# A change to a kernel

A Trainium2 kernel in raw Bass. Each change is traced through the code before it is run; then its result is given, and at the end why.

## The inputs

From the reference program:

~~~python
D_MODEL = 1024
BATCH = 1
SEQ = 256
DEPTH = 1
FOURIER_GROUPS = 4
FOURIER_GROUP_DIM = 128
D_FOURIER = FOURIER_GROUPS * FOURIER_GROUP_DIM
D_CONV = D_MODEL
CONV_WIDTH = 3
N_BRANCHES = 2
D_IN_PROJ = D_FOURIER + 3 * D_CONV + N_BRANCHES * D_MODEL
N_EXPERTS = 16
EC_CAPACITY = 2
D_EXPERT = 2048
N_MOD = 6
RMS_EPS = 1e-6
PLE_DIM = 256
EPS = 1e-6
LRU_WIDTH = 1024
LRU_BLOCKS = 8
LRU_BLOCK = LRU_WIDTH // LRU_BLOCKS
LRU_CONV = 4
LRU_C = 8.0
N_HEADS = 8
HEAD_DIM = 128
N_KV_HEADS = 2
GROUP = N_HEADS // N_KV_HEADS
ATTN_WIDTH = N_HEADS * HEAD_DIM
KV_WIDTH = N_KV_HEADS * HEAD_DIM
IDX_HEADS = 8
IDX_DIM = 64
TOPK_MAX = 256
Q_BLOCK = 128
N_BUCKETS = 32
MAX_DISTANCE = 128
D_FF = 3072
FFN_CONV = 3
IN_SPLITS = (LRU_WIDTH, LRU_WIDTH, ATTN_WIDTH, KV_WIDTH, KV_WIDTH,
             IDX_HEADS * IDX_DIM, IDX_DIM, IDX_HEADS, D_MODEL, D_MODEL)
IN_WIDTH = sum(IN_SPLITS)
DEPTH_3 = 2
N_MIXERS = 3
HEAD_DIM_3 = 64
N_HEADS_3 = D_MODEL // HEAD_DIM_3
D_FF_3 = 2816
def setup_inputs(seed=0):
    out = dict(first_inputs(seed))
    for name, value in second_inputs(seed + 1).items():
        if name != "x":
            out[name + "_2"] = value
    for name, value in third_inputs(seed + 2).items():
        if name != "x":
            out[name + "_3"] = value
    return out
def setup_inputs(seed=0):
    import zlib
    import numpy as np
    out = dict(_drawn_inputs(seed))
    spreads = {}
    factors = {'g_norm_mix': 3.415,
     'b_gate': 7.129,
     'g_norm_moe': 4.852,
     'b_router': 8.0,
     'lru_conv_b_2': 3.728,
     'lru_ba_2': 8.0,
     'lru_bx_2': 8.0,
     'q_norm_2': 7.429,
     'k_norm_2': 7.9,
     'ffn_conv_b_2': 8.0,
     'ple_norm_2': 6.779,
     'ffn1_norm_3': 8.0,
     'mix_norm_3': 8.0,
     'ffn2_norm_3': 8.0,
     'nsa_ck_pe_3': 8.0,
     'swa_sinks_3': 166.33,
     'final_norm_3': 186.408,
     'nsa_cv_pe_3': 8.0}
    for name, (base, spread) in spreads.items():
        noise = np.random.default_rng([zlib.crc32(name.encode()), seed]).standard_normal(out[name].shape)
        drawn = base * np.exp(spread * noise) if base else spread * noise
        out[name] = jnp.asarray(drawn.astype(out[name].dtype))
    for name, factor in factors.items():
        out[name] = (out[name] * factor).astype(out[name].dtype)
    return out
~~~

## The kernel

This version passes the check below. Parts that the changes do not touch are left out, as marked.

~~~python
from contextlib import ExitStack
import numpy as np
import concourse.bass as bass
from concourse import mybir
T, D = 256, 1024
P = 128
TT, DC = T // P, D // P
EPS = 1e-6
NEG = -1e30
NE, CAP, DE = 16, 32, 2048
F2, F3 = 3072, 2816
NSLOT, SLAB = 3, 4096
# ... lines 13 to 53 left out
    at, where, cols = 0, {}, []
# ... lines 55 to 76 left out
def row_inputs(v):
# ... lines 78 to 80 left out
    at, where, rows = 0, {}, []
# ... lines 82 to 95 left out
    def add(self, name, kinds, frees=(), times=1, split=0):
        self.split0[name], self.split_body[name] = self.splits, split
        self.splits += split * times
        for k in range(times):
            self.split_end += [self.batches + k * len(kinds) + f + 1 for f in frees[:split]]
        self.batch0[name], self.work0[name], self.slab0[name] = self.batches, self.works, self.slabs
        self.kinds[name], self.times[name] = kinds, times
        self.slab0_body[name] = len(frees)
        for k in range(times):
            self.slab_end += [self.batches + k * len(kinds) + f + 1 for f in frees]
        self.batches += times * len(kinds)
        self.works += times * kinds.count("W")
        self.slabs += times * len(frees)
# ... lines 109 to 112 left out
def nsa_at(m, part, i=0):
# ... lines 114 to 119 left out
def pv2_at(m, part, d=0):
# ... lines 121 to 123 left out
def swa_at(m, part, i=0):
    if part == "scores":
        return swa_at(m - 2, "first")
    if part == "out":
        return swa_at(m + 1, "first") + (0 if m == 7 else 3 if m < 5 else 2)
    if part == "turned":
# ... lines 130 to 136 left out
MOD_COLS = (range(16), range(8, 16), range(8))
MOD_AFTER = {1: 1, 6: 2}
def make_plan():
    p = Plan()
# ... lines 141 to 150 stand in the diff
    p.add("conv_out", "WWWW", [1, 3], split=2)
    p.add("w_o0", "A", [0], split=1)
    p.add("w_o1", "A", [5], split=1)
    p.add("norm1a", "WW")
# ... lines 155 to 157 left out
    p.add("norm1b", "WW")
    p.add("router", "WW")
# ... lines 160 to 163 left out
    p.add("gather0", "WW")
    cells = "A" * 3 + "W"
    one = cells + cells + "W" + "WW" + "WW" + cells + "A"
# ... lines 167 to 222 left out
def network(nc, dram, out, const_at, col_at, row_at):
# ... lines 224 to 229 left out
    def sb(name, shape):
        return ctx.enter_context(nc.sbuf_tensor(name, shape, fp32))
    twins = {}
    def twinned(name, shape):
        with nc.sbuf_tensor(name, shape, fp32) as plain:
            pass
        twins[name] = ctx.enter_context(nc.sbuf_tensor(f"{name}_r", shape, fp32r))
        return plain
    def sem(name):
        return ctx.enter_context(nc.semaphore(name))
# ... lines 240 to 242 left out
    ring = [twinned(f"ring{i}", [P, SLAB]) for i in range(NSLOT)]
    consts = sb("consts", [P, n_const])
    cols = sb("cols", [P, n_col])
    rows = sb("rows", [P, n_row])
    x = sb("x", [P, TT, D])
    XA, A56 = twinned("XA", [P, 4096]), twinned("A56", [P, 4096])
    xn = XA[:, 0:2048].rearrange("p (t d) -> p t d", t=TT)
# ... lines 250 to 252 left out
    HT = twinned("HT", [P, 4096])
    hT = HT[:, 2048:4096].rearrange("p (c t) -> p c t", t=T)
    AB, AC = twinned("AB", [P, 4096]), twinned("AC", [P, 4096])
    A3, A4 = (twinned(f"A{i}", [P, 2048]) for i in (3, 4))
    XB = twinned("XB", [P, 4096])
    A0, mod_acc = XB[:, 0:2048], XB[:, 2048:4096]
    twins["A0"] = twins["XB"][:, 0:2048]
    A = [A0, AC[:, 0:2048], AC[:, 2048:4096], A3, A4, A56[:, 0:2048], A56[:, 2048:4096], HT[:, 0:2048],
# ... lines 261 to 264 left out
    g_w_high = twins["AC"][:, 3584:3968].rearrange("p (k n) -> p k n", n=48)
    g_w_low = twins["w_nsa_gate"]
# ... lines 267 to 270 left out
    ones = sb("ones", [P, P])
    ones_mean = sb("ones_mean", [P, P])
    diag = sb("diag", [P, TT, P])
# ... lines 274 to 280 left out
    def const(name, shape=None, **k):
        at, n = const_at[name]
        v = consts[:, at:at + n]
        return v.rearrange(shape, **k) if shape else v
# ... lines 285 to 287 left out
        at, n = row_at[name]
# ... lines 289 to 294 left out
    ident = const("ident")
# ... lines 296 to 298 left out
    ss, ms, rstd = narrow(2), narrow(2), narrow(2)
    ss4, rstd_half = narrow(4), narrow(2)
    sg4, ms4, rstd4 = narrow(4), narrow(4), narrow(4)
    c_act = narrow(8)
# ... lines 303 to 305 left out
    uf = A[0][:, 0:1024].rearrange("p (t n) -> p t n", t=TT)
    dft_v = A[1][:, :].rearrange("p (g n) -> p g n", g=4)
# ... lines 308 to 354 left out
    h_high, h_low = h_both[:, 0, :, :], h_both[:, 1, :, :]
    u_high, u_low = fm(twins["AB"][:, 0:2048]), fm(twins["AC"][:, 0:2048])
    h2_high, h2_low = fm(twins["AB"][:, 0:2048]), fm(twins["AB"][:, 2048:4096])
    hid_high = twins["A8"][:, 0:1536].rearrange("p (f t) -> p f t", t=T)
    hid_low = twins["A0"][:, 0:1536].rearrange("p (f t) -> p f t", t=T)
    y_high, y_low = (twins["A0"][:, at:at + 1024].rearrange("p (g t) -> p g t", g=4) for at in (0, 1024))
# ... lines 361 to 363 left out
    def halves(name, s):
        pieces = split_areas(name, s)
        if len(pieces) == 1:
            at, area = pieces[0]
            n = area.shape[1] // 2
            pieces = [(at, area[:, 0:n]), (at + n, area[:, n:2 * n])]
        return pieces
# ... lines 371 to 455 left out
    bank_pair = [ctx.enter_context(nc.psum_tensor(f"bank_pair{i}", [P, 1024], fp32)) for i in range(2)]
    bank = [pair[:, at:at + 512] for pair in bank_pair for at in (0, 512)]
    bank += [ctx.enter_context(nc.psum_tensor(f"bank{i}", [P, 512], fp32)) for i in range(4, 8)]
    acc = [[bank[0], bank[1]], [bank[2], bank[3]]]
    products_done = sem("products_done")
    bank_copied = [sem(f"bank_copied{i}") for i in range(4)]
    slab_loaded = [sem(f"slab_loaded{i}") for i in range(NSLOT)]
# ... lines 463 to 468 stand in the diff
    ident_loaded = sem("ident_loaded")
    tables_loaded = sem("tables_loaded")
    fills_done = sem("fills_done")
    own = {"dve": sem("dve_own")}
    def filled(eng, name, i, it=0):
        eng.wait_ge(products_done, plan.done(name, i) + it * len(plan.kinds[name]))
# ... lines 475 to 481 stand in the diff
    def mod_chunk(eng, n):
        eng.wait_ge(mod_loaded[MOD_CELLS[n]], 16 * MOD_CELLS[:n + 1].count(MOD_CELLS[n]))
        return A[MOD_CELLS[n]]
    def work_bank(name, i):
        return bank[4 + plan.work(name, i) % 4]
    def copied(eng, name, i, it=0):
        w = plan.work(name, i)
        eng.wait_ge(bank_copied[w % 4], w // 4 + 1 + it * (plan.kinds[name].count("W") // 4))
    def frees(ins, name, i):
        return ins.then_inc(bank_copied[plan.work(name, i) % 4], 1)
    class Chain:
        def __init__(self, eng, which):
            self.eng, self.sem, self.n, self.off = eng, own[which], 0, 0
        def __call__(self, ins):
            ins.then_inc(self.sem, 1)
            self.n += 1
            self.eng.wait_ge(self.sem, self.n + self.off)
    def wide(a, dim, n):
        shape = list(a.shape)
        assert shape[dim] == 1
        shape[dim] = n
        return a.broadcast_to(shape)
    names = ("c_act_ready", "mod_added", "mod_ready", "x_new", "squares_done", "mean_ready", "rstd_ready",
             "xn_ready", "conv_ready", "z_ready", "logit_ready", "exp_ready", "prob_ready", "mask_ready",
             "zeroed", "sel_ready", "sel_prob_ready", "xe_ready", "w_scaled", "slots_ready", "e_y_ready", "rows_out", "bias_in",
             "lam_exp_in", "lam_exp_out", "sp_ready", "gate_rows", "ua_ready", "tanh_done", "decay_done", "mult_in",
             "mult_out", "scan_done", "lru_ready", "qk_ready", "relu_used", "att_in", "att_exp",
# ... lines 509 to 515 stand in the diff
    N_INPUTS, N_FILLS = 16 * 9, 4
    R_NORMS = [2, 4, 6, 7, 8, 9, 10, 11]
    def x_parts(k, n):
        return 4 * (k - 1) + n if k <= 2 else 8 + 4 * (k - 4) + n
    def squares_upto(k):
        return (2, 6, 14)[k] if k <= 2 else 14 + 4 * (k - 3)
    def norm_no(k):
        return k + 1 if k <= 2 else k
# ... lines 524 to 531 left out
    def cell_ready(eng, i, pair, m=0):
        if m == 1 or m == 2:
            eng.wait_ge(early_loaded[m - 1], 16)
        if m == 1:
            return XB
        eng.wait_ge(cell_loaded[i % NCELL], 48 * pair + 16 * (i // NCELL + 1))
        return cell[i % NCELL]
    dft_seq = const("dft_seq", "p (t n) -> p t n", t=TT)
    block = ctx.enter_context(nc.Block())
    @block.sync
    def _(sp):
        def k_rows(w, c0, n):
            return w[:, c0:c0 + n].rearrange("(k p) n -> p k n", p=P)
        def two_halves(slot, src, n):
            dst = ring[slot][:, 0:8 * n].rearrange("p (k n) -> p k n", k=8)
            return [(dst[:, 4 * a:4 * a + 4, :], src[:, 4 * a:4 * a + 4, :]) for a in range(2)]
        def row_block(slot, w, r0, n):
            dst = ring[slot][:, 0:n * D].rearrange("p (k n) -> p k n", k=n)
# ... lines 550 to 552 left out
        def row_block_at(slot, w, r0, n):
            dst = ring[slot][:, 0:n * D].rearrange("p (k n) -> p k n", k=n)
# ... lines 555 to 557 left out
        def gate_up(slot, w, f0, width):
            dst = ring[slot][:, :].rearrange("p (k n) -> p k n", k=8)
# ... lines 560 to 562 left out
        def load(name, s, halves, it=0, after=None):
# ... lines 564 to 567 left out
            if n >= NSLOT:
                sp.wait_ge(products_done, (plan.slab_end[n - NSLOT] if after is None else after))
            for dst, src in halves:
                sp.dma_start(dst, src).then_inc(slab_loaded[n % NSLOT], 16)
        def slot(name, s):
            return (plan.slab0[name] + s) % NSLOT
        def dense(name, w, n_slabs, c0=0):
            for s in range(n_slabs):
                load(name, s, two_halves(slot(name, s), k_rows(w, c0 + 512 * s, 512), 512))
        def loop(name, slab):
# ... lines 578 to 580 left out
            with sp.Fori(1, plan.times[name]) as it:
                for s in range(body):
                    n = plan.slab0[name] + body + s
                    load(name, s, slab(s, it), after=plan.slab_end[n - NSLOT] + (it - 1) * len(plan.kinds[name]))
        def modulation(*chunks):
            for n in chunks:
                before = [i for i in range(n) if MOD_CELLS[i] == MOD_CELLS[n]]
                if before:
                    sp.wait_ge(S["mod_added"], before[-1] + 1)
                if n == MOD_CELLS.index(1, DC):
                    sp.wait_ge(products_done, plan.done("dft_b", 1))
                g, k = n // DC, n % DC
                sp.dma_start(A[MOD_CELLS[n]][:, :], dram("w_ada")[k * P:(k + 1) * P, 2048 * g:2048 * g + 2048])\
# ... lines 594 to 600 stand in the diff
            modulation(*chunks_after.get(s, ()))
        load("fourier_out", 0, row_block(slot("fourier_out", 0), dram("w_fourier"), 0, 4))
        load("conv_out", 0, two_halves(slot("conv_out", 0), k_rows(dram("w_conv_out"), 0, 512), 512))
        w_gate_e, w_up_e, w_down_e = dram("w_gate_e"), dram("w_up_e"), dram("w_down_e")
        def expert_cell(i, pair, half=False):
            j, e = i % 12, 2 * pair + i // 12
            if j < 8:
                w = w_gate_e if j < 4 else w_up_e
                src = w[bass.ds(e * D + (j % 4) * 256, 256), :]
# ... lines 610 to 613 left out
            sp.dma_start(cell[i % NCELL][:, at:4096], src[:, at:4096]).then_inc(cell_loaded[i % NCELL], 16)
        def early_cells():
            src = w_down_e[NE * DE - DE:NE * DE - DE + 1024, :].rearrange("(c p k) n -> p c (k n)", c=2, p=P)
            sp.wait_ge(products_done, plan.done("maskT", 0))
            sp.dma_start(XB[:, :], src[:, 0, :]).then_inc(early_loaded[0], 16)
            sp.wait_ge(S["gate_rows"], 2)
            sp.dma_start(late_down, src[:, 1, 0:2048]).then_inc(early_loaded[1], 16)
# ... lines 621 to 627 left out
        for i in range(NCELL):
            if i == 0:
                sp.wait_ge(products_done, plan.done("conv_out", 3))
            if i == 1:
                sp.wait_ge(S["z_ready"], 4)
            if i in (3, 5):
                sp.wait_ge(products_done, plan.done("w_o0" if i == 3 else "w_o1b", 0))
            if i == 7:
                sp.wait_ge(products_done, plan.done("router", 1))
            expert_cell(i, 0)
        early_cells()
        for i in range(NCELL, 24):
            sp.wait_ge(products_done, cell_used(i, 0))
            expert_cell(i, 0)
        with sp.Fori(1, NE // 2 - 1) as pair:
            for i in range(24):
                sp.wait_ge(products_done, cell_used(i, pair))
                expert_cell(i, pair)
        last0 = plan.batch0["experts_last"]
        for i in range(24):
            if i == EARLY:
                continue
            sp.wait_ge(products_done, cell_used(i, NE // 2 - 1) if i < NCELL
# ... lines 651 to 715 left out
    def _(pe):
        mm = nc.tensor.matmul
        def open_bank(name, i, it=0):
            w = plan.work(name, i)
            if w >= 4:
                pe.wait_ge(bank_copied[w % 4], w // 4 + it * (plan.kinds[name].count("W") // 4))
            return bank[4 + w % 4]
        def slab(name, s, it=0):
            return loaded(pe, name, s, it)
        def split_slab(name, s, it=0):
# ... lines 726 to 729 left out
            def at(c, n):
                if c >= second and not whole:
                    whole.append(pe.wait_ge(S["low_ready"], 2 * number))
                start, area = [a for a in areas if a[0] <= c][-1]
                return area[:, c - start:c - start + n], low[:, c:c + n]
            return at
        def mm3(out_, lhs, rhs, start, stop):
            mm(out_, lhs[0], rhs[0], start=start, stop=False, skip_group_check=True)
            mm(out_, lhs[0], rhs[1], start=False, stop=False, skip_group_check=True)
            return mm(out_, lhs[1], rhs[0], start=False, stop=stop, skip_group_check=True)
        def h_parts(k, at=0, n=T):
            return h_high[:, k, at:at + n], h_low[:, k, at:at + n]
        def batch(ins):
            ins.then_inc(products_done, 1)
        def all_copied(name, idx):
            for i in idx:
                copied(pe, name, i)
# ... lines 747 to 770 left out
        def fresh(k):
            def parts(c, at=0, n=T):
                if c % 2:
                    copied(pe, NORMS[k], c // 2)
                else:
                    pe.wait_ge(S["low_norm"], 4 * split_norm(k) + c // 2 + 1)
                return h_parts(c, at, n)
            return parts
        def rstd_row(k):
            pe.wait_ge(S["r_diag"], R_NORMS.index(k) + 1)
            mm(bank[0][:, 0:T], ones[:, :], diag[:, :, :].rearrange("p t j -> p (t j)"), start=True, stop=True)\
                .then_inc(S["r_summed"], 1)
        def feature_major(name, b0, s, src, n_k, n_f=4, stride=512, c0=0, ready=None, behind=None,
                          batches=None):
# ... lines 785 to 820 left out
        def to_acc3(name, s, high, low, h=None, ts=range(TT), ready=None):
            w = split_slab(name, s)
            for t in ts:
                tile = slice(t * P, (t + 1) * P)
                for k in range(DC):
                    if ready and t == ts[0]:
                        ready(k)
                    last = mm3(acc[t][s if h is None else h][:, :], (high[:, k, tile], low[:, k, tile]), w(512 * k, 512),
# ... lines 829 to 831 left out
        def modulation_sum(g):
            pe.wait_ge(S["mod_added"], DC * (g + 1))
            b = open_bank(f"mod{g}", 0)
            for j in MOD_COLS[g]:
                chunk = paired_chunk(mod_acc, j) if g else mod_acc[:, j * P:(j + 1) * P]
                last = mm(b[:, j:j + 1], chunk, ones[:, 0:1], start=True, stop=True)
            batch(last)
# ... lines 839 to 871 stand in the diff
        feature_major3("fourier_out", 0, 0, lambda k: (y_high[:, k, :], y_low[:, k, :]), 4, n_f=8, stride=D)
        pe.wait_ge(S["conv_ready"], 1)
        for s in range(2):
# ... lines 875 to 884 left out
        for k in range(DC):
            last = mm(b[:, 0:NE], ones[:, :], w_shifted[:, k, :], start=(k == 0), stop=(k == DC - 1))
# ... lines 887 to 908 left out
        pe.wait_ge(S["xT_first"], 2)
# ... lines 910 to 915 left out
        pe.wait_ge(S["squares_done"], squares_upto(1))
# ... lines 917 to 1015 left out
        def h2_parts(k, at=0, n=T):
# ... lines 1017 to 1128 left out
        def gate_up_tile(name, i, w, j, it=0, parts=h_parts):
# ... lines 1130 to 1136 left out
        def gate_up_wide(name, i, w, j, it=0, parts=None):
# ... lines 1138 to 1414 left out
    def _(act):
        run = nc.scalar.activation
        def copy_out(name, i, dst, n=512, scale=1.0, rows_=P, it=0):
            filled(act, name, i, it)
            frees(run(dst, work_bank(name, i)[0:rows_, 0:n], ACT.Copy, scale=scale), name, i)
        def squares(k):
            for t in range(TT):
                run(junk[:, t, :], x[:, t, :], ACT.Square, accum_out=ss[:, t:t + 1]).then_inc(S["squares_done"], 1)
        def part_squares(k, h):
            for t in range(TT):
                p = TT * h + t
                act.wait_ge(S["x_new"], x_parts(k, p + 1))
                run(acc[t][h][:, :], x[:, t, 512 * h:512 * h + 512], ACT.Square, scale=D ** -0.5,
                    accum_out=ss4[:, p:p + 1]).then_inc(S["squares_done"], 1)
        def raw_norm(k, name, gain):
            part_squares(k, 0)
            for g in range(4):
                filled(act, name, g)
                for c in range(2):
                    i = 2 * g + c
                    ins = run(h_high[:, i, :], work_bank(name, g)[:, c * T:(c + 1) * T], ACT.Identity,
                              scale=gain[:, i:i + 1])
                ins.then_inc(S["high_norm"], 1)
            part_squares(k, 1)
        def copy_rstd_row(k):
            n = R_NORMS.index(k)
            act.wait_ge(S["r_summed"], n + 1)
            run(r_row[:, :], bank[0][:, 0:T], ACT.Copy).then_inc(S["r_row_ready"], 1)
        def high(name, s, it=0):
            j = split_number(name, s) - 1
            if plan.times[name] == 1 and j >= 2 and not name.startswith("ffn") \
                    and name not in ("attn_out", "w_out2", "nsa_kv0"):
                act.wait_ge(products_done, plan.split_end[j - 2])
            w = loaded(act, name, s, it)
            for at, area in halves(name, s):
                run(area[:, :], w[:, at:at + area.shape[1]], ACT.Copy).then_inc(S["high_ready"], 1)
        def two(name, i, fn):
# ... lines 1452 to 1455 left out
        def rotate(i, bank_, scale=1.0):
            if i > 1:
                act.wait_ge(S["rope_ready"], i - 1)
            for q in range(4):
                to, at = 32 * q, 32 * (q ^ 1)
                ins = run(tmp[i % 2][to:to + 32, :], bank_[at:at + 32, :], ACT.Copy, scale=scale)
            ins.then_inc(S["rope_moved"], 1)
        act.wait_ge(cols_loaded, 16)
        act.wait_ge(fills_done, N_FILLS)
# ... lines 1465 to 1489 stand in the diff
            else:
                high("fourier_out", 0)
            if s == 2:
                act.wait_ge(S["masks16_ready"], 2)
            if s in (0, 6, 8):
                act.wait_ge(S["mod_added"], {0: 9, 6: 23, 8: 24}[s])
            for half in range(2):
                if s < 4:
                    at = 4 * (s % 2) + 2 * half
                    dst = (f_v, f_b)[s // 2][:, at:at + 2, :]
                    copy_out(f"in{s}", half, dst.rearrange("p g t -> p (g t)"))
                if s >= 6:
                    i = 2 * (s - 6) + half
# ... lines 1503 to 1508 stand in the diff
        high("w_o1", 0)
        part_squares(1, 0)
        for g in range(2):
            copy_out("norm1a", g, xT[:, 2 * g:2 * g + 2, :].rearrange("p c t -> p (c t)"))
        for t in range(TT):
            act.wait_ge(S["x_new"], x_parts(1, 3 + t))
            run(acc[t][1][:, :], x[:, t, 512:D], ACT.Square, scale=D ** -0.5,
                accum_out=ss4[:, 2 + t:3 + t]).then_inc(S["squares_done"], 1)
            if t == 0:
                filled(act, "norm1b0", 0)
                for g in range(2):
                    run(xT[:, 4 + 2 * g:6 + 2 * g, 0:P],
                        work_bank("norm1b", g)[:, :].rearrange("p (c t) -> p c t", c=2)[:, :, 0:P], ACT.Copy)\
                        .then_inc(S["xT_first"], 1)
# ... lines 1523 to 1539 left out
        for h in range(2):
            for t in range(TT):
                p = TT * h + t
                act.wait_ge(S["x_new"], x_parts(2, p + 1))
                part = slice(512 * h, 512 * h + 512)
                for dst, src, total in ((acc[t][h][:, :], acc[t][h][:, :], ss4),
                                        (junk[:, t, part], x[:, t, part], sg4)):
                    run(dst, src, ACT.Square, scale=D ** -0.5,
                        accum_out=total[:, p:p + 1]).then_inc(S["squares_done"], 1)
        copy_rstd_row(2)
        for i in range(4):
            two_ = slice(2 * i, 2 * i + 2)
            act.wait_ge(S["h_scaled"], i + 1)
            run(h2_high[:, two_, :], hT[:, two_, :], ACT.Copy).then_inc(S["h2_high"], 1)
# ... lines 1554 to 1579 left out
        def ri(i):
            dst, bias = ((l_a, "lru_ba_2"), (l_i, "lru_bx_2"))[i // 4]
# ... lines 1582 to 1696 left out
        def ffn3(n, k, before=None, i=0):
# ... lines 1698 to 1719 left out
        for b in range(2):
# ... lines 1721 to 1726 left out
            for t in range(TT):
                ins = run(v3[:, b, t, :], work_bank("nsa_kv12", 2 * b + 1)[:, t * T:(t + 1) * T], ACT.Identity,
                          scale=rstd[:, t:t + 1])
# ... lines 1730 to 1765 left out
        for m in range(8):
# ... lines 1767 to 1778 left out
            run(o_high[:, m, :], work_bank("nsa_heads", nsa_at(m, "out"))[:, 0:T], ACT.Copy).then_inc(S["o_high"], 1)
# ... lines 1780 to 1788 left out
        act.wait_ge(S["rstd_ready"], norm_no(10))
        for t in range(TT):
            ins = run(v4[:, t, :], work_bank("swa_kv", 0)[:, T + t * P:T + (t + 1) * P], ACT.Identity,
                      scale=rstd[:, t:t + 1])
# ... lines 1793 to 1799 left out
        def swa_high(m):
            filled(act, "swa_heads", swa_at(m, "out"))
            run(o_high[:, m, :], work_bank("swa_heads", swa_at(m, "out"))[:, 0:T], ACT.Copy).then_inc(S["o_high"], 1)
        for i in range(4):
# ... lines 1804 to 1806 left out
            copy_out("swa_q", Q_AT["swa_q"][i], q3[:, 2 * i:2 * i + 2, :].rearrange("p g t -> p (g t)"),
                     scale=64 ** -0.5)
# ... lines 1809 to 1823 left out
    def _(pool):
        pool.dma_start(cols[:, :], dram("cols")).then_inc(cols_loaded, 16)
        fills = [(ones[:, :], 1.0), (ones_mean[:, :], 1.0 / P),
                 (neg_half[:, :], -0.5), (eps_col[:, :], EPS)]
        assert len(fills) == N_FILLS
        for dst, v in fills:
            nc.gpsimd.memset(dst, v).then_inc(fills_done, 1)
        mod_chunk(pool, 1)
        pool.dma_start(x[:, :, :], dram("x").rearrange("(t p) d -> p t d", p=P)).then_inc(x_loaded, 16)
        pool.dma_start(consts[:, 0:P], dram("consts")[:, 0:P]).then_inc(ident_loaded, 16)
        pool.wait_ge(fills_done, N_FILLS)
        def rsqrt(k):
            pool.wait_ge(S["mean_ready"], norm_no(k))
            dst, src = (rstd4, ms4) if k == 2 else (rstd, ms)
# ... lines 1838 to 1844 stand in the diff
                 (w_router[:, :, :].rearrange("p (c q) n -> p c q n", q=2), dram("w_router").rearrange("(c p q) n -> p c q n", p=P, q=2)),
                 (w_kiwi[:, :, :], dram("w_in_2")[:, 4096:4168].rearrange("(k p) n -> p k n", p=P)),
                 (w_nsa_gate[:, :, :], dram("nsa_w_in_3")[:, 2560:2608].rearrange("(k p) n -> p k n", p=P)),
                 (ck_w2[:, :], dram("nsa_ck_w2_3")), (cv_w2[:, :], dram("nsa_cv_w2_3")),
# ... lines 1849 to 1851 left out
        for dst, src in loads:
            pool.dma_start(dst, src).then_inc(inputs_loaded, 16)
# ... lines 1854 to 1863 left out
        src = bass.AP(tensor=skew.tensor, offset=T - 1 - P, ap=[[8 * 512 - 1, P], [512, 8], [1, T]])
# ... lines 1865 to 1870 left out
        pool.dma_start(row("gate_m"), wide(dram("final_norm"), 0, P)).then_inc(S["final_row_in"], 16)
        for k in range(4, len(NORMS)):
            rsqrt(k)
    @block.vector
    def _(dve):
        v = nc.vector
# ... lines 1877 to 1893 stand in the diff
                at, area = halves(name, s)[half]
                dve.wait_ge(S["high_ready"], 2 * split_number(name, s, it) - 1 + half)
                part = slice(at, at + area.shape[1])
                v.tensor_tensor(twins[f"ring{slot}"][:, part], ring[slot][:, part], area[:, :].bitcast(fp32),
                                      ALU.subtract).then_inc(S["low_ready"], 1)
        def low_norm(k, name, gain):
            for i in range(DC):
                if i % 2 == 0:
                    dve.wait_ge(S["high_norm"], 4 * split_norm(k) + i // 2 + 1)
                ins = v.scalar_tensor_tensor(h_low[:, i, :], work_bank(name, i // 2)[:, (i % 2) * T:(i % 2 + 1) * T],
                                             gain[:, i:i + 1], h_high[:, i, :].bitcast(fp32),
                                             ALU.mult, ALU.subtract)
                if i % 2:
                    frees(ins, name, i // 2)
                else:
                    ins.then_inc(S["low_norm"], 1)
        def rstd_diag(k):
# ... lines 1911 to 1914 left out
            ins.then_inc(S["r_diag"], 1)
        def rstd_row_in(k):
            dve.wait_ge(S["r_row_ready"], R_NORMS.index(k) + 1)
# ... lines 1918 to 1934 left out
        def mod_add(*chunks):
            for n in chunks:
                w, c_k = mod_chunk(dve, n), c_act[:, n % DC:n % DC + 1]
                if n % DC:
                    dve.wait_ge(S["mod_added"], n)
                    ins = v.scalar_tensor_tensor(mod_acc[:, :], w[:, :], c_k, mod_acc[:, :], ALU.mult, ALU.add)
                else:
                    if n:
                        filled(dve, f"mod{n // DC - 1}", 2 if n > DC else 0)
# ... lines 1944 to 1952 stand in the diff
            frees(v.tensor_tensor(modc[:, 16 * g + j:16 * g + j + n], work_bank(name, 0)[:, j:j + n],
                                  col("b_ada", 16 * g + j, n), ALU.add), name, 0)
            for h in range(2 if g else 0):
                filled(dve, name, 1 + h)
                dst = row("gate_m" if g == 1 else "gate_f")[:, 512 * h:512 * h + 512]
                frees(v.tensor_tensor(dst, work_bank(name, 1 + h)[:, :], dst, ALU.add), name, 1 + h)
        def modulated_gain(dst, groups, scale_at, g):
            for m in groups:
                copied(dve, f"mod{m}", 0)
            v.scalar_tensor_tensor(dst, modc[:, scale_at:scale_at + 8], 1.0, col(g, 0, 8), ALU.add, ALU.mult)\
# ... lines 1963 to 1989 stand in the diff
                    v.tensor_copy(dst, src).then_inc(S["masks16_ready"], 1)
            if s == 2:
                modulation(1)
            mod_add(*{0: (12, 13, 14), 1: (15,)}.get(s, (12 + 2 * s, 13 + 2 * s) if s < 6 else ()))
# ... lines 1994 to 2031 left out
        for i in range(4):
            filled(dve, "fourier_out", i)
            two = slice(2 * i, 2 * i + 2)
# ... lines 2035 to 2038 left out
        for i in range(4):
# ... lines 2040 to 2042 left out
            two = slice(2 * i, 2 * i + 2)
# ... lines 2044 to 2059 left out
        for dst, by in ((w_scaled, g_moe), (w_shifted, modc[:, 24:32])):
            v.tensor_tensor(dst, w_router[:, :, :], wide(by.rearrange("p (k a) -> p k a", a=1), 2, NE), ALU.mult)\
                .then_inc(S["w_scaled"], 1)
        def add_gated(t, h, gate):
            part = slice(512 * h, 512 * h + 512)
# ... lines 2065 to 2097 left out
        for half in range(2):
            part = slice(64 * half, 64 * half + 64)
# ... lines 2100 to 2104 left out
        src = probT
# ... lines 2106 to 2212 left out
        for i in range(4):
            two = slice(2 * i, 2 * i + 2)
            v.tensor_tensor(hT[:, two, :], h_raw[:, two, :], r_two, ALU.mult).then_inc(S["h_scaled"], 1)
        for i in range(4):
            two = slice(2 * i, 2 * i + 2)
# ... lines 2218 to 2222 left out
            v.tensor_scalar(x[:, t, :], x[:, t, :], rstd4[:, t:t + 1], None, ALU.mult).then_inc(S["x_scaled"], 1)
# ... lines 2224 to 2322 left out
        def gated_lru(i):
            copied(dve, "gate_a", i)
            filled(dve, "lru_out", i)
            two = slice(2 * i, 2 * i + 2)
# ... lines 2327 to 2340 left out
        for m in range(4):
            i, two = pv2_at(m, "out"), slice(2 * m, 2 * m + 2)
# ... lines 2343 to 2348 left out
        for i in range(4):
            copied(dve, "gate_b", GATE_B_AT[i])
            filled(dve, "attn_out", i)
            two = slice(2 * i, 2 * i + 2)
# ... lines 2353 to 2523 left out
        for half in range(2):
            part = slice(64 * half, 64 * half + 64)
# ... lines 2526 to 2532 left out
        for i, (src, pe_) in enumerate(((kp, "nsa_ck_pe_3"), (vp, "nsa_cv_pe_3"))):
# ... lines 2534 to 2621 left out
        for half in range(2):
# ... lines 2623 to 2629 left out
        def swa_max(m):
            nm, two = nm3[:, 0, m % 2, :, :], slice(2 * m, 2 * m + 2)
# ... lines 2632 to 2692 left out
~~~

## The check

Each version is built for the chip and then run in the instruction-level simulator with its race detector on. The run must end, and the outputs must be finite and agree with the reference within bounds. A version can fail by a data race, a semaphore race, a deadlock, NaN or inf, wrong values, a read of memory that it has not written, or a refusal by the build. The simulator fills memory that was never written with NaN and refuses most reads of bytes that still belong to an earlier tile.

## Change 1, to the kernel above

~~~diff
--- before.py
+++ after.py
@@ -141,10 +141,10 @@
     p.add("norm0", "AAAA")
     p.add("mod0", "W")
     p.add("uf", "WW", [1], split=1)
-    p.add("dft_a", "WWWW")
-    p.add("dft_b", "WW")
     for s in range(10):
         p.add(f"in{s}", "WW", [1], split=1)
+        if s < 2:
+            p.add(*(("dft_a", "WWWW"), ("dft_b", "WW"))[s])
         if s in MOD_AFTER:
             p.add(f"mod{MOD_AFTER[s]}", "WWW")
     p.add("fourier_out", "WWWW", [3], split=1)
@@ -463,6 +463,7 @@
     cell_loaded = [sem(f"cell_loaded{i}") for i in range(NCELL)]
     early_loaded = [sem(f"early_loaded{i}") for i in range(2)]
     mod_loaded = {i: sem(f"mod_loaded{i}") for i in sorted(set(MOD_CELLS))}
+    first_half = [sem(f"first_half{i}") for i in range(2)]
     inputs_loaded = sem("inputs_loaded")
     cols_loaded = sem("cols_loaded")
     x_loaded = sem("x_loaded")
@@ -475,7 +476,7 @@
     def loaded(eng, name, s, it=0):
         n = plan.slab0[name] + s
         per_pass = plan.slab0_body[name] // NSLOT * 32 if plan.times[name] > 1 else 0
-        eng.wait_ge(slab_loaded[n % NSLOT], 32 * (n // NSLOT + 1) + it * per_pass)
+        eng.wait_ge(slab_loaded[n % NSLOT], 32 * (n // NSLOT + (n % NSLOT > 0)) + it * per_pass)
         return ring[n % NSLOT]
     def split_number(name, s, it=0):
         return plan.split0[name] + s + 1 + it * plan.split_body[name]
@@ -509,7 +510,7 @@
              "att_ready", "merged_ready", "merged_whole", "lru_whole", "o2_high", "conv_in", "gelu_done", "rope_ready", "rope_moved", "final_row_in", "high_ready",
              "low_ready", "high_norm", "h0_split", "y_high", "o_high", "hid_whole", "hid_split", "cmp_x_ready", "cmp_in",
              "cmp_exp", "cmp_ready", "max3_ready", "exp3_done", "masks16_ready", "p3_ready", "out_ready",
-             "out_stored", "low_norm", "x_scaled", "h_even", "relu_done", "h0_copied", "h_scaled", "h2_high", "h2_split", "xT_first", "r_diag", "r_summed", "r_row_ready", "rope_table", "ple_gated", "g_w_high", "g_w_low")
+             "out_stored", "low_norm", "x_scaled", "h_even", "relu_done", "h0_copied", "h_scaled", "h2_high", "h2_split", "xT_first", "r_diag", "r_summed", "r_row_ready", "rope_table", "ple_gated", "g_w_high", "g_w_low", "h0_whole", "h0_first", "mod_front")
     S = {n: sem(n) for n in names}
     NORMS = ["norm0", "norm1", "g_final", "norm2", "norm3", "norm4", "ffnorm0", "nsa_norm", "ffnorm1",
              "ffnorm2", "swa_norm", "ffnorm3", "final"]
@@ -594,7 +595,8 @@
                     .then_inc(mod_loaded[MOD_CELLS[n]], 16)
         modulation(*range(8))
         w_in = dram("w_in")
-        dense("uf", w_in, 1)
+        for half, (dst, src) in enumerate(two_halves(slot("uf", 0), k_rows(w_in, 0, 512), 512)):
+            sp.dma_start(dst, src).then_inc(first_half[half], 16)
         chunks_after = {1: range(8, 12), 2: range(12, 16), 3: (16, 17), 4: (18, 19), 5: (20, 21), 6: (22, 23)}
         for s in range(10):
             dense(f"in{s}", w_in, 1, 512 + 512 * s)
@@ -839,33 +841,59 @@
             for h in range(2 if g else 0):
                 b, at = open_bank(f"mod{g}", 1 + h), 1024 * (g - 1) + 512 * h
                 batch(mm(b[:, :], ones[:, :], mod_acc[:, at:at + 512], start=True, stop=True))
+        def warm(n):
+            for _ in range(n):
+                mm(bank[7][:, :], ones[:, :], wide(ones[:, 0:1], 1, 512), start=True, stop=True)
+        def first_modulation_sum():
+            b = open_bank("mod0", 0)
+            for j in MOD_COLS[0]:
+                if j == 0:
+                    pe.wait_ge(S["mod_front"], 1)
+                if j == 8:
+                    pe.wait_ge(S["mod_added"], DC)
+                last = mm(b[:, j:j + 1], mod_acc[:, j * P:(j + 1) * P], ones[:, 0:1], start=True, stop=True)
+            batch(last)
+        pe.wait_ge(S["mod_added"], 5)
+        warm(8)
         first_normT()
-        modulation_sum(0)
+        first_modulation_sum()
+        b = open_bank("uf", 0)
+        for k in range(DC):
+            if k % 2 == 0:
+                pe.wait_ge(S["h0_whole"], k // 2 + 1)
+            if k % 4 == 0:
+                pe.wait_ge(first_half[k // 4], 16)
+            last = mm(b[:, :], hT[:, k, 0:P], ring[0][:, 512 * k:512 * k + 512], start=(k == 0), stop=(k == DC - 1))
+        batch(last)
         w = split_slab("uf", 0)
-        for t in range(TT):
-            b = open_bank("uf", t)
-            for k in range(DC):
-                if t == 0 and k % 2 == 0:
-                    pe.wait_ge(S["h0_split"], k // 2 + 1)
-                last = mm3(b[:, :], h_parts(k, t * P, P), w(512 * k, 512), k == 0, k == DC - 1)
-            batch(last)
-        all_copied("uf", range(2))
-        pe.wait_ge(tables_loaded, 16)
-        for g in range(4):
-            b = open_bank("dft_a", g)
-            for t in range(TT):
-                last = mm(b[:, :], uf[:, t, g * P:(g + 1) * P], dft_seq[:, t, :], start=(t == 0), stop=(t == 1))
-            batch(last)
-        all_copied("dft_a", range(4))
-        for i in range(2):
-            b = open_bank("dft_b", i)
-            for j in range(2):
-                mm(b[:, j * T:(j + 1) * T], const("dft_cos"), dft_v[:, 2 * i + j, 0:T], start=True, stop=False)
-                last = mm(b[:, j * T:(j + 1) * T], const("dft_sin"), dft_v[:, 2 * i + j, T:2 * T],
-                          start=False, stop=True)
-            batch(last)
+        b = open_bank("uf", 1)
+        for k in range(DC):
+            if k % 2 == 0:
+                pe.wait_ge(S["h0_split"], k // 2 + 1)
+            last = mm3(b[:, :], h_parts(k, P, P), w(512 * k, 512), k == 0, k == DC - 1)
+        batch(last)
+        pe.wait_ge(S["h0_first"], 1)
+        def transform_a():
+            all_copied("uf", range(2))
+            pe.wait_ge(tables_loaded, 16)
+            for g in range(4):
+                b = open_bank("dft_a", g)
+                for t in range(TT):
+                    last = mm(b[:, :], uf[:, t, g * P:(g + 1) * P], dft_seq[:, t, :], start=(t == 0), stop=(t == 1))
+                batch(last)
+        def transform_b():
+            all_copied("dft_a", range(4))
+            for i in range(2):
+                b = open_bank("dft_b", i)
+                for j in range(2):
+                    mm(b[:, j * T:(j + 1) * T], const("dft_cos"), dft_v[:, 2 * i + j, 0:T], start=True, stop=False)
+                    last = mm(b[:, j * T:(j + 1) * T], const("dft_sin"), dft_v[:, 2 * i + j, T:2 * T],
+                              start=False, stop=True)
+                batch(last)
         for s in range(10):
             feature_major3(f"in{s}", 0, 0, h_parts)
+            if s < 2:
+                (transform_a, transform_b)[s]()
             if s in MOD_AFTER:
                 modulation_sum(MOD_AFTER[s])
         all_copied("dft_b", range(2))
@@ -1465,25 +1493,34 @@
         run(c_act, col("c", 0, 8), ACT.Silu).then_inc(S["c_act_ready"], 1)
         act.wait_ge(x_loaded, 16)
         squares(0)
-        high("uf", 0)
+        act.wait_ge(ident_loaded, 16)
+        act.wait_ge(S["rstd_ready"], norm_no(0))
+        for t in range(TT):
+            run(diag[:, t, :], ident, ACT.Copy, scale=rstd[:, t:t + 1]).then_inc(S["xn_ready"], 1)
+        for half, (at, area) in enumerate(halves("uf", 0)):
+            act.wait_ge(first_half[half], 16)
+            run(area[:, :], ring[0][:, at:at + area.shape[1]], ACT.Copy).then_inc(S["high_ready"], 1)
         act.wait_ge(S["mod_ready"], 1)
-        for g in range(4):
-            filled(act, "norm0", g)
-            for c in range(2):
-                k = 2 * g + c
-                for dst in (hT[:, k, :], h_high[:, k, :]):
-                    ins = run(dst, bank[g][:, c * T:(c + 1) * T], ACT.Identity,
+        for dst, made in ((hT, "h0_whole"), (h_high, "h0_copied")):
+            for g in range(4):
+                filled(act, "norm0", g)
+                for c in range(2):
+                    k = 2 * g + c
+                    ins = run(dst[:, k, :], bank[g][:, c * T:(c + 1) * T], ACT.Identity,
                               scale=g_mix[:, k:k + 1], bias=modc[:, k:k + 1])
-            ins.then_inc(S["h0_copied"], 1)
+                ins.then_inc(S[made], 1)
         high("in0", 0)
         for t in range(TT):
             copy_out("uf", t, uf[:, t, :])
-        for g in range(4):
-            copy_out("dft_a", g, dft_v[:, g, :])
-        for i in range(2):
-            filled(act, "dft_b", i)
-            run(y_high[:, 2 * i:2 * i + 2, :].rearrange("p g t -> p (g t)"), work_bank("dft_b", i)[:, :],
-                ACT.Copy).then_inc(S["y_high"], 1)
+        def transform_copies(s):
+            if s == 0:
+                for g in range(4):
+                    copy_out("dft_a", g, dft_v[:, g, :])
+            if s == 1:
+                for i in range(2):
+                    filled(act, "dft_b", i)
+                    run(y_high[:, 2 * i:2 * i + 2, :].rearrange("p g t -> p (g t)"), work_bank("dft_b", i)[:, :],
+                        ACT.Copy).then_inc(S["y_high"], 1)
         for s in range(10):
             if s < 9:
                 high(f"in{s + 1}", 0)
@@ -1503,6 +1540,7 @@
                     dst = (f_ga, f_gb)[i // 4]
                     two(f"in{s}", half, lambda f, b: run(dst[:, 2 * (i % 4) + f, :], b, ACT.Sigmoid,
                                                          bias=col("b_gate", 2 * i + f)))
+            transform_copies(s)
         high("conv_out", 0)
         high("conv_out", 1)
         high("w_o0", 0)
@@ -1838,7 +1876,8 @@
             nc.gpsimd.tensor_tensor(out=dst, in0=src, in1=neg_half[:, 0:src.shape[1]], op=ALU.pow)\
                 .then_inc(S["rstd_ready"], 1)
         rsqrt(0)
-        loaded(pool, "uf", 0)
+        for half in range(2):
+            pool.wait_ge(first_half[half], 16)
         pool.dma_start(consts[:, P:n_const], dram("consts")[:, P:n_const]).then_inc(tables_loaded, 16)
         pool.wait_ge(S["mod_added"], 3)
         loads = [(rows[:, :], wide(dram("rows"), 0, P)), (masks_in, dram("masks")),
@@ -1877,17 +1916,9 @@
         link = Chain(dve, "dve")
         def mean(k):
             dve.wait_ge(S["squares_done"], squares_upto(k))
-            if k == 0:
-                v.tensor_scalar(ms, ss, 1.0 / D, EPS, ALU.mult, ALU.add).then_inc(S["mean_ready"], 1)
-            else:
-                v.scalar_tensor_tensor(ms, ss4[:, 0:2], EPS, ss4[:, 2:4], ALU.add, ALU.add)\
-                    .then_inc(S["mean_ready"], 1)
+            v.scalar_tensor_tensor(ms, ss4[:, 0:2], EPS, ss4[:, 2:4], ALU.add, ALU.add)\
+                .then_inc(S["mean_ready"], 1)
             dve.wait_ge(S["rstd_ready"], norm_no(k))
-        def normalise(k, rows=False):
-            mean(k)
-            for t in range(TT):
-                dst, src = (xn, x[:, t, :]) if rows else (diag, ident)
-                v.tensor_scalar(dst[:, t, :], src, rstd[:, t:t + 1], None, ALU.mult).then_inc(S["xn_ready"], 1)
         def low(name, s, it=0, which=(0, 1)):
             slot = (plan.slab0[name] + s) % NSLOT
             for half in which:
@@ -1944,9 +1975,15 @@
                     ins = v.tensor_scalar(mod_acc[:, :], w[:, :], c_k, None, ALU.mult)
                 ins.then_inc(S["mod_added"], 1)
         mod_add(*range(6))
-        dve.wait_ge(ident_loaded, 16)
-        normalise(0)
-        mod_add(6, 7)
+        dve.wait_ge(S["squares_done"], squares_upto(0))
+        v.tensor_scalar(ms, ss, 1.0 / D, EPS, ALU.mult, ALU.add).then_inc(S["mean_ready"], 1)
+        mod_add(6)
+        w7 = mod_chunk(dve, DC - 1)
+        dve.wait_ge(S["mod_added"], DC - 1)
+        for half, made in enumerate(("mod_front", "mod_added")):
+            part = slice(1024 * half, 1024 * half + 1024)
+            v.scalar_tensor_tensor(mod_acc[:, part], w7[:, part], c_act[:, DC - 1:DC], mod_acc[:, part],
+                                   ALU.mult, ALU.add).then_inc(S[made], 1)
         def modulation(g):
             name, j, n = f"mod{g}", MOD_COLS[g][0], len(MOD_COLS[g])
             filled(dve, name, 0)
@@ -1963,27 +2000,30 @@
                 .then_inc(S["mod_ready"], 1)
         modulation(0)
         modulated_gain(g_mix, (0,), 8, "g_norm_mix")
-        low("uf", 0, which=(0,))
+        low("uf", 0)
         for g in range(4):
-            if g == 1:
-                low("uf", 0, which=(1,))
             dve.wait_ge(S["h0_copied"], g + 1)
             two = slice(2 * g, 2 * g + 2)
-            v.tensor_tensor(h_low[:, two, :], hT[:, two, :], h_high[:, two, :].bitcast(fp32), ALU.subtract)\
+            v.tensor_tensor(h_low[:, two, P:T], hT[:, two, P:T], h_high[:, two, P:T].bitcast(fp32), ALU.subtract)\
                 .then_inc(S["h0_split"], 1)
+        filled(dve, "uf", 0)
+        v.tensor_tensor(h_low[:, :, 0:P], hT[:, :, 0:P], h_high[:, :, 0:P].bitcast(fp32), ALU.subtract)\
+            .then_inc(S["h0_first"], 1)
         low("in0", 0)
         mod_add(*range(8, 12))
-        for i in range(2):
-            dve.wait_ge(S["y_high"], i + 1)
-            two = slice(2 * i, 2 * i + 2)
-            frees(v.tensor_tensor(y_low[:, two, :].rearrange("p g t -> p (g t)"), work_bank("dft_b", i)[:, :],
-                                  y_high[:, two, :].rearrange("p g t -> p (g t)").bitcast(fp32), ALU.subtract),
-                  "dft_b", i)
+        def transform_low():
+            for i in range(2):
+                dve.wait_ge(S["y_high"], i + 1)
+                two = slice(2 * i, 2 * i + 2)
+                frees(v.tensor_tensor(y_low[:, two, :].rearrange("p g t -> p (g t)"), work_bank("dft_b", i)[:, :],
+                                      y_high[:, two, :].rearrange("p g t -> p (g t)").bitcast(fp32), ALU.subtract),
+                      "dft_b", i)
         for s in range(8):
             if s == 7:
                 modulation(2)
             low(f"in{s + 1}", 0)
             if s == 1:
+                transform_low()
                 dve.wait_ge(tables_loaded, 16)
                 dve.wait_ge(inputs_loaded, N_INPUTS)
                 for dst, src in ((ident16[:, :], ident), (masks16[:, :, :].rearrange("p a s -> p (a s)"), masks_in)):
~~~

### Trace

1. The hunks in diff order.
   - Plan: `dft_a` and `dft_b` move from before `in0` to after `in0` and after `in1`. Batch numbers, work numbers and banks 4-7 shift.
   - New semaphores `first_half0/1`.
   - `loaded`: the count becomes `32 * (n // NSLOT + (n % NSLOT > 0))`.
   - New semaphores `h0_whole`, `h0_first`, `mod_front`.
   - SP: the uf slab goes to ring slot 0 in two DMAs on `first_half`.
   - PE: `warm` on bank 7, a split `mod0` sum, an fp32 product for uf batch 0 from `hT` and `ring[0]`, transforms inside the loop.
   - ACT: writes `diag`; casts uf by halves; writes `hT` first and `h_high` after; transform copies move into the loop.
   - Pool: waits for `first_half`.
   - DVE: `normalise` is gone; chunk 7 runs in two halves; `low("uf", 0)` runs whole; `h_low` is made in two column parts; `transform_low` moves to s == 1.

2. Plan numbers. Batches: norm0 1-4, mod0 5, uf 6-7, in0 8-9, dft_a 10-13, in1 14-15, dft_b 16-17, mod1 18-20. Works: mod0 0, uf 1-2, in0 3-4, dft_a 5-8, in1 9-10, dft_b 11-12, mod1 13-15, in2 16-17. The PE program runs in0, `transform_a`, in1, `transform_b`, `modulation_sum(1)`, which is the same order. `open_bank("dft_b", 0)` has w = 11, bank 7, and waits for `bank_copied[3]` >= 2, from works 3 and 7; ACT frees both in the s == 0 pass. Numbering agrees.

3. Ring counts. Slab 0 no longer increments `slab_loaded[0]`. Slab 1 (in0, slot 1) waits for 32, slab 2 for 32, slab 3 (in2, slot 0) for 32 * (1 + 0) = 32, which is the first increment that slot 0 now gets. Slab 4 waits for 64, slab 6 for 64. The formula is right on each slot. Each `first_half` semaphore has one DMA, so 16 means that all of it landed, as the DMA page of the Trainium skill requires of a wait.

4. `warm(8)` reads `ones` and writes bank 7. The PE waits for `mod_added` >= 5. ACT waits for `fills_done` before the Silu that makes `c_act`, and `mod_add` multiplies by `c_act`; the DVE wait on `c_act_ready` is in left-out lines. The next user of bank 7 is work 3, also the PE, with `start=True`. Nobody reads the warm result. No fault in the printed lines.

5. `diag` on ACT. `act.wait_ge(ident_loaded, 16)` covers `ident`, and `rstd_ready` >= 1 covers `rstd`. That needs `mean_ready`, which DVE raises after chunks 0-5 and `squares_done`; ACT has already issued its squares. No cycle. `xn_ready` gets two increments as before. The scale is a per-partition operand, a form the ScalarE page allows.

6. Chunk 7. DVE waits for `mod_added` >= 7, then the columns 0:1024 raise `mod_front` and the columns 1024:2048 raise `mod_added` to 8. The PE's j = 0..7 read columns 0:1024 after `mod_front`; j = 8 waits for `mod_added` >= 8. Chunk 8 overwrites `mod_acc` only after `filled(dve, "mod0", 0)`. Closed.

7. uf batch 0 on the PE. It reads
   `mm(b[:, :], hT[:, k, 0:P], ring[0][:, 512 * k:512 * k + 512], ...)`
   with waits `S["h0_whole"]` >= k // 2 + 1 and `first_half[k // 4]` >= 16. The operand is the raw fp32 slab. Question: does anything change `ring[0]` while these eight products run?

8. The body of `low` writes
   `v.tensor_tensor(twins[f"ring{slot}"][:, part], ring[slot][:, part], area[:, :].bitcast(fp32), ALU.subtract)`.
   `twinned` allocates the plain tensor, leaves that context, and then allocates the `_r` tensor of the same shape, so the twin takes the same bytes. The subtraction therefore replaces the slab by its residue in place. For uf, `slot = (plan.slab0["uf"] + 0) % NSLOT = 0`, which is `ring[0]`.

9. What orders that write? DVE issues `modulation(0)`, `modulated_gain` (raises `mod_ready`), then `low("uf", 0)`. Its only waits are `high_ready` >= 1 and >= 2. ACT raises both after its casts, which stand before `act.wait_ge(S["mod_ready"], 1)`. So once `mod_ready` is raised, DVE can start rewriting `ring[0]`.
   The PE's first read needs `h0_whole` >= 1, and ACT makes that only after `mod_ready`, two Identity runs later. For k = 0, ACT is still producing `hT` while DVE may already write columns of the first half; for k = 6 the PE needs `h0_whole` = 4, after eight runs.

10. Could a later wait save it? `filled(dve, "uf", 0)` waits for batch 6, the end of these products, but it stands after `low("uf", 0)` and after the four `h_low` parts; it protects only `h_low[:, :, 0:P]`. On the PE side `low_ready` is a matter for `split_slab`, called after batch 0. So neither side waits for the other: no edge from the PE reads to the DVE writes, and none from the writes to the reads. As the architecture page of the Trainium skill says, engines run in parallel and only semaphores order them; unsynchronised access to the same memory is a hazard.
    In the version before, the PE read `ring[0]` only through `split_slab`, so rewriting it early was harmless. The new raw read makes the same write conflict.

11. Values. If DVE wins, the first 128 tokens of uf are multiplied by the residue of the weights, a small part of them, so the Fourier branch is wrong as well. The unordered pair itself comes first.

12. The rest of `h`. ACT writes `hT` and then `h_high`; `h0_copied` g + 1 is raised after both, and DVE reads `hT` and `h_high` columns P:T for uf batch 1. The other columns are written after batch 6, and the PE waits for `h0_first` before in0. Ordered.

13. Transforms. `uf` and `y_high` share A0[:, 0:1024]; `y_high` is written after `dft_b`, hence after `dft_a` read `uf`. `transform_low` waits for `y_high`, frees both `dft_b` banks, and precedes `mod_add(15)` on DVE. mod1 needs work banks 5, 6, 7; bank 7's last user, work 11, is freed there.
    SP waits for `plan.done("dft_b", 1)` = 17 at the first chunk from 8 on that uses cell 1. If that chunk were among 8-11, DVE's `mod_add(*range(8, 12))` would stand before `low("in1", 0)`, which `dft_b` now needs, and a cycle would arise. `MOD_CELLS` is left out, so that stays undecided. If it is among 12-14, `low("in1")` comes first and nothing cycles.

14. Weighing. The certain fault is the unordered pair on `ring[0]`: DVE's in-place `low("uf", 0)` against the PE's raw fp32 read in uf batch 0. It exists on every schedule and is met early in the run. Wrong values follow from it, and the possible cycle over cell 1 rests on an unseen list. The forecast is a data race in SBUF.

Verdict before the run: it fails with a data race (chance of passing: 4 in 100).

### Result

The version failed with a data race.

~~~text
RaceCondition: Single-core race (core 0)
READ(ring0) without proper synchronization with prior op WRITE(ring0_r) which is DVE instruction #13, but this READ is only synchronized with DVE instructions through #12.
Prior Instruction I-12328 : DVE TensorTensor wait:S[high_ready]>=1 out=[dt.float32r@ring0_r_set:[[4096, 128], [1, 2048]]] in=[dt.float32@ring0_set:[[4096, 128], [1, 2048]], dt.float32@AB_r_set:[[4096, 128], [1, 2048]]] op=AluOpType.subtract  update:S[low_ready]++1
Current Instruction I-1031 :  PE Matmult wait:S[first_half0]>=16 out=[dt.float32@bank5_set:[[512, 128], [1, 512]]] in=[dt.float32@ring0_set:[[4096, 128], [1, 512]], dt.float32@HT_set+2048:[[4096, 128], [1, 128]]] start_tensor_calc=True stop_tensor_calc=False tile_size=(128, 128) tile_position=(0, 0) 
~~~

## Trying a fix

Steps 8 to 10 found this fault: DVE instruction #13, waiting for high_ready >= 1, is the first half of low("uf", 0) writing ring0_r; I-1031 reads ring0 after first_half0 >= 16. The repair can order both residue writes after batch 6; the existing filled wait can serve.

~~~diff
--- before.py
+++ after.py
@@ -2001,5 +2001,4 @@
         modulation(0)
         modulated_gain(g_mix, (0,), 8, "g_norm_mix")
-        low("uf", 0)
         for g in range(4):
             dve.wait_ge(S["h0_copied"], g + 1)
@@ -2008,4 +2007,5 @@
                 .then_inc(S["h0_split"], 1)
         filled(dve, "uf", 0)
+        low("uf", 0)
         v.tensor_tensor(h_low[:, :, 0:P], hT[:, :, 0:P], h_high[:, :, 0:P].bitcast(fp32), ALU.subtract)\
             .then_inc(S["h0_first"], 1)
~~~

Batch 6 needs the raw halves and h0_whole, never low_ready, so the moved wait closes no cycle; batch 7 still waits for the residue. No count changes, and low("uf", 0) still precedes low("in0", 0). The main risk is a second fault hidden by this early stop: the cell 1 order of step 13, or an area shared with the moved transforms in lines left out. Chance of passing: 82 in 100.

The patched version passed the check.

The pass confirms that batch 6 now precedes both residue writes and that the new order closes no cycle; the patched version was not run on a chip. The try speaks of a moved wait, but `filled(dve, "uf", 0)` stays where it was: the call `low("uf", 0)` moved to stand behind it. The patch cures the fault and keeps the raw product. It gives up an overlap: the first half has its last raw reader at k = 3, yet its rewrite waits for all eight products. Both rewrites also follow the four `h_low` parts now. The check asked for no other change.

## Why change 1 failed

The deciding rule comes from the architecture page of the Trainium skill: engines run in parallel and only semaphores order them. In the first kernel the PE used this slab only through `split_slab`, so its products took the residue as intended, and no raw read stood in the way of the in-place write. A chip could read residue instead of weights too (not run).

The trace in hindsight. Steps 8 to 10 decided it, and they hold. Recounted and agreeing: batches 6-7 for uf, works 5-8 for `dft_a`, work 11 in bank 7, waits of 32 and 64 on slabs 3 and 6, `h0_whole` 4 at k = 6. Step 11's wrong values were not run. Step 13 rested on the left-out `MOD_CELLS` for a possible cycle; the patched version keeps that wait and chunk order and runs to the end, so no such cycle exists. Step 4 leaned on a left-out `c_act_ready` wait.

To carry over. When a change makes one engine read a buffer raw that another engine later rewrites in place, under the same name or a twin name, look for a wait on the reader's completion, direct or through a chain of waits, ahead of that rewrite, for each part that is rewritten.
